# A change to a kernel

A Trainium2 kernel in raw Bass. Each change is traced through the code before it is run; then its result is given, and at the end why.

## The inputs

From the reference program:

~~~python
D_MODEL = 1024
BATCH = 1
SEQ = 1024
DEPTH = 1
DEC_BATCH = 8
DEC_SEQ = 8
PAST_LEN = 1024
PAGE_SIZE = 128
DIL_GROUPS = ((128, 1), (512, 4), (2048, 16))
N_GROUPS = 3
N_SLOTS = 8
HEAD_DIM = 64
ATT_W = N_GROUPS * N_SLOTS * HEAD_DIM
ATT_OUT = N_SLOTS * HEAD_DIM
ROPE_THETA = 10000.0
BAND_BLOCK = 128
D_CONV = D_MODEL
CONV_WIDTH = 3
PEER_HEADS = 8
PEER_N_KEYS = 128
PEER_N_EXPERTS = PEER_N_KEYS * PEER_N_KEYS
PEER_D_KEY = 256
PEER_TOPK = 16
PEER_CHUNK = 128
LN_EPS = 1e-5
DEEPNORM_ALPHA = (2.0 * DEPTH) ** 0.25
DEEPNORM_BETA = (8.0 * DEPTH) ** -0.25
N_IN = 3 * ATT_W + 3 * D_CONV + 2 * D_MODEL
NEG_INF = -1e30
kernel_name = "dilated_conv_peer_hybrid_step"
~~~

The reference program's inputs, by name, type and shape:

~~~text
x_prompt: float32 [1, 1024, 1024]
x_sample: float32 [8, 8, 1024]
cache_kv_w128: float32 [1, 8, 128, 2, 8, 64]
cache_kv_w512: float32 [1, 8, 512, 2, 8, 64]
cache_kv_w2048: float32 [1, 8, 1024, 2, 8, 64]
state_conv: float32 [1, 8, 2, 1024]
w_in: float32 [1, 1024, 9728]
conv_w: float32 [1, 3, 1024]
w_branch_attn: float32 [1, 512, 1024]
w_branch_conv: float32 [1, 1024, 1024]
w_out: float32 [1, 1024, 1024]
ln1_g: float32 [1, 1024]
ln1_b: float32 [1, 1024]
peer_w_q: float32 [1, 1024, 2048]
peer_keys_1: float32 [1, 128, 128]
peer_keys_2: float32 [1, 128, 128]
peer_u: float32 [1, 16384, 1024]
peer_v: float32 [1, 16384, 1024]
ln2_g: float32 [1, 1024]
ln2_b: float32 [1, 1024]
~~~

## The kernel

This version passes the check below. Parts that the changes do not touch are left out, as marked.

~~~python
import math
from contextlib import ExitStack
from dataclasses import dataclass
import numpy as np
import concourse.bass as bass
from concourse import mybir
from concourse.alu_op_type import AluOpType as ALU
ACT = mybir.ActivationFunctionType
F32 = mybir.dt.float32
F32R = mybir.dt.float32r
BF16 = mybir.dt.bfloat16
U32 = mybir.dt.uint32
AX = mybir.AxisListType
P = 128
D = 1024
KD = D // P
# ... lines 17 to 19 left out
T = SEQ + NS
NT = (T + P - 1) // P
PT = SEQ // P
SLOTS, HD, NG = 8, 64, 3
AW = SLOTS * HD
ATT_W = NG * AW
SP = SLOTS // 2
# ... lines 27 to 31 left out
HEADS, KEYS, TOPK = 8, 128, 16
# ... lines 33 to 36 left out
TA = GTILES * P
TB = T - TA
NST = 2 * DB
CS = NST + 3
# ... lines 41 to 55 left out
LATE = Half("B", GTILES, NT - GTILES, TA, TB, ((0, TB // 2), (TB // 2, TB // 2)), SEQ - TA)
# ... lines 57 to 62 left out
def split3(pe, out, lh, ll, rh, rl, first, last):
    pe.matmul(out, lh, rh, start=first, stop=False)
    pe.matmul(out, lh, rl, start=False, stop=False)
    return pe.matmul(out, ll, rh, start=False, stop=last)
def prompt_attn(nc, io, k):
    W3 = NG * P
    NC = 4
# ... lines 70 to 73 left out
    NU = len(units)
# ... lines 75 to 93 left out
    with ExitStack() as c:
        def sb(n, s, d=F32):
            return c.enter_context(nc.sbuf_tensor(n, s, d))
        def sem(n):
            return nc.alloc_semaphore(n)
# ... lines 99 to 104 left out
        tmp = sb("rope_tmp", [P, 2, W3])
# ... lines 106 to 109 left out
        with nc.sbuf_tensor("w_parts_k", [P, 2, KD, W3], F32R) as w2:
# ... lines 111 to 115 left out
        ps = c.enter_context(nc.psum_tensor("a_ps", [P, 8, 512], F32))
# ... lines 117 to 154 left out
        def _(sp):
# ... lines 156 to 166 left out
            def keep_rows(s, which, buf):
                for g in range(NG):
                    first = (SEQ - min(GROUPS[g][0], SEQ)) // P
                    cols = slice(g * P, (g + 1) * P)
# ... lines 171 to 252 left out
                st = mine[:, 0, where, h] if kind == "N" else mine[:, 1, r_tile(where), h]
# ... lines 254 to 339 left out
                st = mine[:, 0, where, h] if kind == "N" else mine[:, 1, r_tile(where), h]
# ... lines 341 to 347 left out
                dst = O[:, 0, where] if kind == "N" else O[:, 1, r_tile(where)]
# ... lines 349 to 439 left out
                q = where if kind == "N" else r_tile(where)
# ... lines 441 to 585 left out
def conv_gates(nc, io, k, half, y0, rows):
    UNITS = (0, 2, 1, 3, 4)
    NU, NC, N = len(UNITS), len(half.chunks), half.n
# ... lines 589 to 592 left out
    with ExitStack() as c:
        def sb(n, s, d=F32):
            return c.enter_context(nc.sbuf_tensor(n + half.name, s, d))
        def sem(n):
            return nc.alloc_semaphore(n + half.name)
# ... lines 598 to 605 left out
        ps = c.enter_context(nc.psum_tensor("c_ps" + half.name, [P, 8, 512], F32))
# ... lines 607 to 787 left out
def branches(nc, io, k, half, y0, rows):
    KW = SP + KD
    NC, N = len(half.chunks), half.n
    at_row = spread(y0, rows, [1] * KD)
    with ExitStack() as c:
        def sb(n, s, d=F32):
            return c.enter_context(nc.sbuf_tensor(n + half.name, s, d))
        def sem(n):
            return nc.alloc_semaphore(n + half.name)
# ... lines 797 to 804 left out
        ps = c.enter_context(nc.psum_tensor("r_ps" + half.name, [P, 8, 512], F32))
# ... lines 806 to 810 left out
        cols = slice(half.lo, half.lo + N)
# ... lines 812 to 899 left out
class Norm:
    def __init__(self, nc, c, name, gain, bias, affine):
        def sb(n, s):
            return c.enter_context(nc.sbuf_tensor(f"{name}_{n}", s, F32))
        def sem(n):
            return nc.alloc_semaphore(f"{name}_{n}")
# ... lines 906 to 919 left out
    def stats(self, dve, x, n, update):
        y = self.y[:n, x]
        dve.scalar_tensor_tensor(out=y, in0=self.res[:n, x], scalar=ALPHA, in1=update, op0=ALU.mult,
                                 op1=ALU.add).then_inc(self.summed, 1)
# ... lines 924 to 933 left out
    def scale(self, dve, t, x, n):
# ... lines 935 to 937 left out
        dve.scalar_tensor_tensor(out=self.y[:n, x], in0=self.y[:n, x], scalar=self.rstd[:n, x:x + 1], in1=self.bias[:n],
                                 op0=ALU.mult, op1=ALU.add).then_inc(self.ready, 1)
def mix_ln1(nc, io, k, half, y0, rows):
    TL = half.tiles
    at_row = spread(y0, rows, [1] * TL)
    with ExitStack() as c:
        def sb(n, s, d=F32):
            return c.enter_context(nc.sbuf_tensor(n + half.name, s, d))
        def sem(n):
            return nc.alloc_semaphore(n + half.name)
# ... lines 948 to 963 left out
        N = Norm(nc, c, "n1" + half.name, io["ln1_g"], io["ln1_b"], affine)
        ml = sb("m_l", [P, 2, KD, P], F32R)
        ps = c.enter_context(nc.psum_tensor("m_ps" + half.name, [P, 2, 2, D], F32))
# ... lines 967 to 974 left out
        hh, hl = k["h" + half.name + "h"], k["h" + half.name + "l"]
# ... lines 976 to 983 left out
        def _(sp):
            def load_residual(i):
                if i >= 2:
                    sp.wait_ge(N.summed, i - 1)
                sp.dma_start(N.res[:n_of(i), i % 2], x_rows(i)).then_inc(res_in[i % 2], 16)
# ... lines 989 to 992 left out
        def _(act):
# ... lines 994 to 1001 left out
            for kk in range(KD):
                act.wait_ge(wraw_in[kk], 16 * (1 if half is EARLY else 2))
                act.activation(wh[:, kk], wraw[:, kk], ACT.Copy).then_inc(w_hi, 1)
            act.wait_ge(N.eps_ready, 1)
            def turned(i):
                n = n_of(i)
                act.wait_ge(h_turned, i + 1)
                act.activation(hh[:, :, i * P:i * P + n], ps[:, 1, i % 2].rearrange("p (j n) -> p j n", j=KD)[:, :, :n],
                               ACT.Copy).then_inc(ht_hi, 1)
# ... lines 1011 to 1019 left out
        def _(dve):
            N.start(dve)
            def split(i):
                x, n = i % 2, n_of(i)
                dve.wait_ge(m_hi, i + 1)
                for part in range(2):
                    rng = slice(part * KD // 2, (part + 1) * KD // 2)
# ... lines 1027 to 1029 left out
            for kk in range(KD):
                dve.wait_ge(w_hi, kk + 1)
                dve.tensor_tensor(wl[:, kk], wraw[:, kk], wh[:, kk].bitcast(F32), ALU.subtract).then_inc(w_lo, 1)
            def turned(i):
                n = n_of(i)
                cols = slice(i * P, i * P + n)
                dve.wait_ge(ht_hi, i + 1)
                dve.tensor_tensor(hl[:, :, cols], ps[:, 1, i % 2].rearrange("p (j n) -> p j n", j=KD)[:, :, :n],
                                  hh[:, :, cols].bitcast(F32), ALU.subtract).then_inc(ht_lo, 1)
            for i in range(TL):
# ... lines 1040 to 1049 left out
                if i == 0:
                    dve.wait_ge(N.consts, 32)
# ... lines 1052 to 1057 left out
        def _(pool):
            for i in range(TL):
                x, n = i % 2, n_of(i)
                at = (half.first + i) * P
                pool.wait_ge(N.ready, i + 1)
                pool.dma_start(io["s_h"][at:at + n], N.y[:n, x]).then_inc(h_out[x], 16)
# ... lines 1064 to 1068 left out
        def _(pe):
            def turn(i):
                x, n = i % 2, n_of(i)
                pe.wait_ge(N.ready, i + 1)
# ... lines 1073 to 1077 left out
            for i in range(TL):
                x, n = i % 2, n_of(i)
                pe.wait_ge(m_lo, i + 1)
                if i >= 2:
                    pe.wait_ge(N.summed, i - 1)
                for a in range(2):
                    for kk in range(KD):
                        if i == a == 0:
                            pe.wait_ge(w_lo, kk + 1)
# ... lines 1087 to 1093 left out
def retrieve_early(nc, io, k):
    half = EARLY
    K = TOPK
    TL, N = half.tiles, half.n
# ... lines 1098 to 1107 left out
    with ExitStack() as c:
        def sb(n, s, d=F32):
            return c.enter_context(nc.sbuf_tensor(n, s, d))
        def sem(n):
            return nc.alloc_semaphore(n)
# ... lines 1113 to 1129 left out
        hot = sb("q_hotA", [P, 2, TL, K, K])
# ... lines 1131 to 1134 left out
        ex, tot, rtot = sb("exA", [P, 2, TL, K]), sb("totA", [P, TL]), sb("rtotA", [P, TL])
        count, one, tick = sb("count16A", [P, K]), sb("oneA", [P, 1]), sb("q_tickA", [P, 1])
        sel, eidf = sb("selA", [P, 3, TL, P]), sb("eid_fA", [P, TL, P])
# ... lines 1138 to 1141 left out
        hh, hl = k["hAh"], k["hAl"]
        ps = c.enter_context(nc.psum_tensor("q_psA", [P, 8, 512], F32))
# ... lines 1144 to 1203 left out
        def _(act):
            def split_w(h, x):
# ... lines 1206 to 1210 left out
                act.activation(wh[:, x], raw[:, x], ACT.Copy).then_inc(w_hi, 1)
            def query(h, x):
# ... lines 1213 to 1218 left out
                act.activation(qh[:, x], ps[:, QB_AT], ACT.Copy).then_inc(q_hi, 1)
            def scores(h):
                if h >= 2:
                    act.wait_ge(topped, h - 1)
                for x in range(2):
                    act.wait_ge(s_ready, 2 * h + x + 1)
                    act.activation(s1[:, h % 2, x], ps[:, SC_AT].rearrange("p (t n) -> p t n", n=P),
                                   ACT.Copy).then_inc(s_copied, 1)
            def weights(h):
                act.wait_ge(e_ready, h + 1)
                act.activation(ex[:, h % 2], ex[:, h % 2], ACT.Exp).then_inc(e_done, 1)
            def one_hot(h, x):
# ... lines 1231 to 1233 left out
                act.activation(hot[:, x], hot[:, x], ACT.Relu, bias=one[:], scale=-1.0).then_inc(hot_ready, 1)
            def copy_queries(b):
# ... lines 1236 to 1239 left out
                for h in range(2):
                    rng = slice(h * HD, (h + 1) * HD)
# ... lines 1242 to 1244 left out
                act.activation(KT[:, :, P:P + NEW], st[:, 1], ACT.Copy).then_inc(st_done, 1)
# ... lines 1246 to 1250 left out
            def copy_probs(b):
# ... lines 1252 to 1256 left out
                act.activation(PTs[:NEW, CT], ps[:NEW, 5, P:2 * P], ACT.Copy).then_inc(pt_done, 1)
            def copy_out(b):
# ... lines 1259 to 1262 left out
                act.activation(O[:], ps[:, 5, 2 * P:3 * P], ACT.Copy, scale=rden[:]).then_inc(o_copied, 1)
            def keep(b):
                act.wait_ge(o_turned, b + 1)
                for h in range(2):
                    rng = slice(h * HD, (h + 1) * HD)
# ... lines 1268 to 1273 left out
            act.activation(kh[:], ps[:, SC_AT, :2 * P].rearrange("p (x n) -> p x n", x=2), ACT.Copy).then_inc(keys_hi, 1)
# ... lines 1275 to 1304 left out
        def _(pool):
            def split_w(h, x):
# ... lines 1307 to 1309 left out
                pool.tensor_tensor(wl[:, x], raw[:, x], wh[:, x].bitcast(F32), ALU.subtract).then_inc(w_lo, 1)
            def query(h, x):
                pool.wait_ge(q_hi, 2 * h + x + 1)
                pool.tensor_tensor(ql[:, x], qf[:], qh[:, x].bitcast(F32), ALU.subtract).then_inc(q_lo, 1)
            def distances(h):
# ... lines 1315 to 1317 left out
                for x in range(2):
                    pool.tensor_tensor(hot[:, x], hlf[:, h % 2, x].unsqueeze(3).to_broadcast([P, TL, K, K]),
                                       count[:].unsqueeze(1).unsqueeze(1).to_broadcast([P, TL, K, K]),
                                       ALU.subtract).then_inc(dist_ready, 1)
            def look_up(h, x):
# ... lines 1323 to 1326 left out
                pool.tensor_tensor(hot[:, x, :, :, :K // 2], hot[:, x, :, :, :K // 2], hot[:, x, :, :, K // 2:],
                                   ALU.add).then_inc(looked_up, 1)
# ... lines 1329 to 1346 left out
        def _(dve):
# ... lines 1348 to 1350 left out
            dve.tensor_tensor(kl[:], ps[:, SC_AT, :2 * P].rearrange("p (x n) -> p x n", x=2), kh[:].bitcast(F32),
                              ALU.subtract).then_inc(keys_lo, 1)
# ... lines 1353 to 1367 left out
            def pairs(h):
# ... lines 1369 to 1378 left out
                dve.tensor_tensor(ex[:, p], sc[:], sc[:, :, 0:1].to_broadcast([P, TL, K]), ALU.subtract).then_inc(e_ready, 1)
# ... lines 1380 to 1390 left out
                dve.tensor_tensor(hlf[:, p, 1], posf[:, 0], first[:], ALU.subtract).then_inc(pos_ready, 1)
# ... lines 1392 to 1439 left out
        def _(pe):
# ... lines 1441 to 1448 left out
            def key_scores(h):
                for x in range(2):
# ... lines 1451 to 1455 left out
                    for t in range(TL):
                        cols = slice(t * P, (t + 1) * P)
# ... lines 1458 to 1491 left out
            def weigh_values(b):
# ... lines 1493 to 1496 left out
                for j in range(CT + 1):
                    for s in range(SP):
                        cols = slice(s * P, (s + 1) * P)
                        w, x = (PTs, V[:, j, cols]) if j < CT else (PTs[:NEW], new[:, 2, cols])
# ... lines 1501 to 1515 left out
            for i in range(HEADS + 1):
                if i < HEADS:
# ... lines 1518 to 1526 left out
                    turn(i + 1)
                if i < HEADS:
# ... lines 1529 to 1534 stand in the diff
    TL, N = half.tiles, half.n
    FULL = half.prompt // P
    NU = 2 * HEADS
    with ExitStack() as c:
        def sb(n, s, d=F32):
            return c.enter_context(nc.sbuf_tensor(n + half.name, s, d))
        def sem(n):
            return nc.alloc_semaphore(n + half.name)
# ... lines 1543 to 1546 left out
        qf = sb("q_full", [P, N])
        qh, ql = sb("q_h", [P, 2, N], F32R), sb("q_l", [P, 2, N], F32R)
# ... lines 1549 to 1554 left out
        hot = sb("q_hot", [P, 2, TL, K, K])
        sc = sb("best", [P, TL, K])
        pos, posf = sb("best_pos", [P, 3, TL, K], U32), sb("best_pos_f", [P, 3, TL, K])
        first = sb("row_first", [P, TL, K])
        hlf = sb("pos_parts_f", [P, 2, 2, TL, K])
        ex, tot, rtot = sb("ex", [P, 2, TL, K]), sb("tot", [P, TL]), sb("rtot", [P, TL])
# ... lines 1561 to 1567 stand in the diff
        w_hi, w_lo = sem("q_w_hi"), sem("q_w_lo")
        q_ready = sem("q_ready")
        q_hi, q_lo = sem("q_hi"), sem("q_lo")
        s_ready = sem("q_s_ready")
        s_copied = sem("q_s_copied")
        topped = sem("topped")
        e_ready, e_done = sem("e_ready"), sem("e_done")
        hot_free = sem("q_hot_free")
# ... lines 1576 to 1586 stand in the diff
            for i in (HEADS - 2, HEADS - 1):
                query(i, i % 2, i < HEADS - 1)
                choose(i - 2, i % 2)
            choose(HEADS - 2, 0)
            choose(HEADS - 1, 1)
        w_view = io["peer_w_q"][0].rearrange("(k p) (h x c) -> x h p k c", p=P, x=2, c=P)
        @block.sync
        def _(sp):
# ... lines 1595 to 1604 stand in the diff
            act.sem_inc(q_hi, NC)
            act.wait_ge(keys_turned, 1)
            act.activation(kh[:], ps[:, 7, :2 * P].rearrange("p (x n) -> p x n", x=2), ACT.Copy).then_inc(keys_hi, 1)
# ... lines 1608 to 1613 stand in the diff
                        act.wait_ge(q_ready, h * (2 * NC) + (x * NC + y + 1 + 2 * NC))
                        act.wait_ge(s_ready, h * 2 + (x + 1))
                        act.wait_ge(q_lo, h * (2 * NC) + (x * NC + y + 1))
                        act.activation(qf[:, a:a + w], ps[:, y, :w], ACT.Copy)
# ... lines 1618 to 1623 stand in the diff
                    act.activation(s1[:NS, p, x, FULL], ps[:NS, 4, :P], ACT.Copy).then_inc(s_copied, 1)
            def exp(h, p):
                act.wait_ge(e_ready, h + 1)
                act.activation(ex[:, p], ex[:, p], ACT.Exp).then_inc(e_done, 1)
            def one_hot(h):
                for x in range(2):
                    act.wait_ge(dist_ready, h * 2 + (x + 1))
                    act.activation(hot[:, x], hot[:, x], ACT.Square)
                    act.drain()
                    act.activation(hot[:, x], hot[:, x], ACT.Relu, bias=one[:], scale=-1.0).then_inc(hot_ready, 1)
            act.wait_ge(one_ready, 1)
            for x in range(2):
                split_w(0, x)
# ... lines 1637 to 1642 stand in the diff
            pool.sem_inc(w_lo, 2)
            pool.sem_inc(q_lo, NC)
            pool.memset(one[:], 1.0).then_inc(one_ready, 1)
            def split_w(h, x):
                pool.wait_ge(w_hi, h * 2 + (x + 1))
                pool.tensor_tensor(wl[:, x], raw[:, x], wh[:, x].bitcast(F32), ALU.subtract).then_inc(w_lo, 1)
            def queries(h, more=True):
                for x in range(2):
                    for y, (a, w) in enumerate(half.chunks):
                        pool.wait_ge(q_hi, h * (2 * NC) + (x * NC + y + 1 + NC))
                        pool.tensor_tensor(ql[:, x, a:a + w], qf[:, a:a + w], qh[:, x, a:a + w].bitcast(F32),
# ... lines 1654 to 1659 stand in the diff
                for x in range(2):
                    pool.tensor_tensor(hot[:, x], hlf[:, p, x].unsqueeze(3).to_broadcast([P, TL, K, K]),
                                       count[:].unsqueeze(1).unsqueeze(1).to_broadcast([P, TL, K, K]),
                                       ALU.subtract).then_inc(dist_ready, 1)
                for x in range(2):
                    pool.wait_ge(hot_ready, h * 2 + (x + 1))
                    pool.tensor_tensor(hot[:, x], hot[:, x], ixf[:, p, x].unsqueeze(2).to_broadcast([P, TL, K, K]),
                                       ALU.mult)
                    pool.drain()
                    pool.tensor_tensor(hot[:, x, :, :, :K // 2], hot[:, x, :, :, :K // 2], hot[:, x, :, :, K // 2:],
                                       ALU.add).then_inc(looked_up, 1)
# ... lines 1671 to 1681 left out
        def _(dve):
# ... lines 1683 to 1687 left out
            dve.tensor_tensor(kl[:], ps[:, 7, :2 * P].rearrange("p (x n) -> p x n", x=2), kh[:].bitcast(F32),
                              ALU.subtract).then_inc(keys_lo, 1)
# ... lines 1690 to 1700 left out
            def top(h, p):
# ... lines 1702 to 1706 left out
                for row, rows, cols, at in ((0, A, K, 0), (A, K - A, B, A * K)):
                    m = dve.tensor_tensor(cand[:, :, at:at + rows * cols].rearrange("p t (a b) -> p t a b", b=cols),
                                          v[:, 0, :, row:row + rows].unsqueeze(3).to_broadcast([P, TL, rows, cols]),
                                          v[:, 1, :, :cols].unsqueeze(2).to_broadcast([P, TL, rows, cols]), ALU.add)
# ... lines 1711 to 1715 left out
                dve.tensor_tensor(ex[:, p], sc[:], sc[:, :, 0:1].to_broadcast([P, TL, K]), ALU.subtract).then_inc(e_ready, 1)
# ... lines 1717 to 1721 left out
                dve.scalar_tensor_tensor(hlf[:, p, 0], posf[:, 2], float(A * K // B - A), posf[:, 1], ALU.subtract, ALU.max)
                dve.drain()
                dve.tensor_scalar(first[:], hlf[:, p, 0], float(B), float(A * K - A * B), ALU.mult, ALU.add)
# ... lines 1725 to 1727 left out
                dve.tensor_tensor(hlf[:, p, 1], posf[:, 0], first[:], ALU.subtract).then_inc(pos_ready, 1)
            def finish(h, p):
                dve.wait_ge(e_done, h + 1)
                dve.tensor_reduce(tot[:], ex[:, p], AX.X, ALU.add)
# ... lines 1732 to 1749 stand in the diff
            top(HEADS - 1, 1)
            finish(HEADS - 2, 0)
            for y in range(y0 + first_rows, y0 + first_rows + last_rows):
                row_step(dve, k, y)
            finish(HEADS - 1, 1)
        @block.tensor
        def _(pe):
            pe.sem_inc(q_ready, 2 * NC)
            pe.sem_inc(s_ready, 2)
            pe.wait_ge(consts, 48)
            for x in range(2):
# ... lines 1761 to 1767 stand in the diff
                        pe.wait_ge(q_hi, h * (2 * NC) + (x * NC + y + 1))
                        for kk in range(KD):
# ... lines 1770 to 1775 stand in the diff
                        n = rows_of(half.first + t)
# ... lines 1777 to 1782 stand in the diff
    NB = TB // GB
    NTB = LATE.tiles
    NGR = GB // GT
    RB = 4
    with ExitStack() as c:
        def sb(n, s, d=F32):
            return c.enter_context(nc.sbuf_tensor(n, s, d))
        def sem(n):
            return nc.alloc_semaphore(n)
        sel = k["sel"]
        selT = sb("selT", [P, 3, TB])
        count = sb("count", [P, P])
        hot = sb("hot", [P, RB, 2, GT, P])
        blk = sb("gate_block", [P, 2, P, GB])
        ps = c.enter_context(nc.psum_tensor("g_ps", [P, 8, 512], F32))
# ... lines 1798 to 1807 left out
        def _(sp):
            sp.dma_start(count[:], io["c_count"]).then_inc(count_in, 16)
            for e in range(2):
                sp.dma_start(k["u_raw"][:, e], io["peer_uT"][e]).then_inc(k["u_in"][e], 16)
# ... lines 1812 to 1817 left out
        def _(act):
            for y in range(NTB):
                n = rows_of(LATE.first + y)
                act.wait_ge(t_ready, y + 1)
                act.activation(selT[:, :, y * P:y * P + n], ps[:, 4 + y % 2, :3 * P].rearrange("p (w n) -> p w n", w=3)[:, :, :n],
                               ACT.Copy).then_inc(t_done, 1)
            act.wait_ge(count_in, 16)
            act.activation(ps[:, 6, :P], count[:], ACT.Copy).then_inc(count_ready, 1)
            def copy(i):
# ... lines 1827 to 1830 left out
                act.activation(blk[:, 1 - b % 2, :, at * GT:(at + 1) * GT].rearrange("p i t -> p t i"),
                               ps[:, i % RB].rearrange("p (t i) -> p t i", t=GT), ACT.Copy).then_inc(g_done, 1)
# ... lines 1833 to 1853 left out
        def _(pe):
            for y in range(NTB):
# ... lines 1856 to 1858 left out
                for w in range(3):
                    m = pe.transpose(ps[:, 4 + y % 2, w * P:w * P + n], sel[:n, w, y], k["ident"][:n, :n])
                m.then_inc(t_ready, 1)
            for i in range(NGRP):
# ... lines 1863 to 1865 left out
                for y in range(GT):
                    m = pe.matmul(ps[:, i % RB, y * P:(y + 1) * P], hot[:, i % RB, 0, y], hot[:, i % RB, 1, y],
                                  start=True, stop=True)
                m.then_inc(g_ready, 1)
def experts(nc, io, k, y0):
    GE = 8
    NGE = KEYS // GE
    NSL = 2 * KD
    NPAIR = KEYS // 2
    NB = TB // GB
    CW = TB // 2
    CS = GE + 2
    VR, VS = 4, 3
    at_row = spread(y0, NSTEP - y0, ([5] * GE + [3] * NSL) * NGE)
    with ExitStack() as c:
        def sb(n, s, d=F32):
            return c.enter_context(nc.sbuf_tensor(n, s, d))
        def sem(n):
            return nc.alloc_semaphore(n)
        sb("u_place", [P, 2, D])
        uraw, vraw = k["u_raw"], sb("v_raw", [P, VR, 4 * P])
        uh, ul = sb("u_h", [P, 2, D], F32R), sb("u_l", [P, 2, D], F32R)
        vh, vl = sb("v_h", [P, VS, 4 * P], F32R), sb("v_l", [P, VS, 4 * P], F32R)
        ch, cl = sb("coef_h", [P, CS, TB], F32R), sb("coef_l", [P, CS, TB], F32R)
        gate = sb("x_gate", [P, 2, NB, 2, GB])
# ... lines 1891 to 1897 stand in the diff
        a_ready = sem("a_ready")
        gelu_done = sem("gelu_done")
        c_full, c_hi, c_done = sem("c_full"), sem("c_hi"), sem("c_done")
# ... lines 1901 to 1903 left out
        u_view, v_view = io["peer_uT"], io["peer_vQ"]
        g_view = io["s_g"].rearrange("i p b n -> i p (b n)")
# ... lines 1906 to 1916 stand in the diff
                if p >= 2:
                    sp.wait_ge(c_full, 2 * p - 2)
# ... lines 1919 to 1941 left out
            for g in range(-1, NGE):
# ... lines 1943 to 1945 left out
                        move_tiles(slot)
                        slot += 1
# ... lines 1948 to 1953 stand in the diff
                        move_tiles(slot)
                        slot += 1
            sp.wait_ge(k["f_out"], 16 * GTILES)
# ... lines 1957 to 1973 stand in the diff
                if e >= CS:
                    act.wait_ge(o_ready, NSL * ((e - CS) // GE + 1))
                act.activation(ch[:, e % CS], tmp[:, e % 2], ACT.Copy).then_inc(c_hi, 1)
            def split_v(n):
# ... lines 1978 to 1982 left out
                act.activation(vh[:, n % VS], vraw[:, n % VR], ACT.Copy).then_inc(v_hi, 1)
# ... lines 1984 to 1991 left out
            for g in range(-1, NGE):
# ... lines 1993 to 1998 left out
                for j in range(GE):
                    e = GE * g + GE + 2 + j
                    if e <= KEYS:
# ... lines 2002 to 2004 left out
                    if e < KEYS:
# ... lines 2006 to 2012 left out
            for r in range(y0 + RING, NSTEP):
                fetch_rows(pool, k, io, r)
# ... lines 2015 to 2024 stand in the diff
                dve.wait_ge(v_hi, n + 1)
                dve.tensor_tensor(vl[:, n % VS], vraw[:, n % VR], vh[:, n % VS].bitcast(F32), ALU.subtract).then_inc(v_lo, 1)
            def coefs(e):
# ... lines 2028 to 2034 stand in the diff
                dve.wait_ge(c_hi, e + 1)
                dve.tensor_tensor(cl[:, e % CS], tmp[:, e % 2], ch[:, e % CS].bitcast(F32), ALU.subtract).then_inc(c_done, 1)
            def add(g, d):
                n = g * KD + d
                out = acc[:, d].rearrange("p (y n) -> p y n", y=2)
                new = ps[:, 4 + 2 * (n % 2):6 + 2 * (n % 2), :CW]
# ... lines 2041 to 2043 left out
                else:
                    dve.tensor_tensor(out, new, out, ALU.add).then_inc(o_added, 1)
# ... lines 2046 to 2056 left out
            for g in range(-1, NGE):
                if g >= 0:
                    for m in range(NSL):
                        if 1 <= m < NSL - 2:
                            split_v(g * NSL + m + 2)
                        if m >= 2 and m % 2 == 0:
                            add(g, m // 2 - 1)
                        rows(slot)
                        slot += 1
                    add(g, KD - 1)
                for j in range(GE):
                    e = GE * g + GE + 2 + j
                    if e <= KEYS:
                        coef_rest(e - 1)
                    if e < KEYS:
# ... lines 2072 to 2075 left out
                    if g < NGE - 1:
                        rows(slot)
                        slot += 1
# ... lines 2079 to 2091 stand in the diff
            def values(g, m):
                n, d, half = g * NSL + m, g * KD + m // 2, m % 2
                if m == 0:
                    pe.wait_ge(c_done, GE * (g + 1))
# ... lines 2096 to 2098 left out
                for y in range(2):
                    for b in range(4):
                        s, cols = (GE * g + 4 * half + b) % CS, slice(y * CW, (y + 1) * CW)
                        o = split3(pe, ps[:, 4 + 2 * (d % 2) + y, :CW], vh[:, n % VS, b * P:(b + 1) * P],
                                   vl[:, n % VS, b * P:(b + 1) * P], ch[:, s, cols], cl[:, s, cols],
# ... lines 2104 to 2107 left out
            for g in range(-1, NGE):
# ... lines 2109 to 2111 left out
                for j in range(GE):
                    if GE * g + GE + 2 + j < KEYS:
                        activations(GE * g + GE + 2 + j)
def ln2_out(nc, io, k):
    ORDER = tuple(range(GTILES, NT)) + tuple(range(GTILES))
    NY = 4
    with ExitStack() as c:
        def sb(n, s):
            return c.enter_context(nc.sbuf_tensor(n, s, F32))
        def sem(n):
            return nc.alloc_semaphore(n)
# ... lines 2123 to 2127 left out
        ps = c.enter_context(nc.psum_tensor("f_ps", [P, NY, D], F32))
# ... lines 2129 to 2134 left out
        def _(sp):
            for i, t in enumerate(ORDER):
# ... lines 2137 to 2140 left out
                if i == 0:
                    sp.dma_start(gain[:], io["ln2_g"].to_broadcast([P, D])).then_inc(consts, 16)
                    sp.dma_start(bias[:], io["ln2_b"].to_broadcast([P, D])).then_inc(consts, 16)
        @block.tensor
        def _(pe):
            pe.wait_ge(alpha_ready, 1)
            for i, t in enumerate(ORDER):
# ... lines 2148 to 2151 left out
                for a in range(2):
                    cols = slice(a * 512, (a + 1) * 512)
# ... lines 2154 to 2162 left out
        def _(dve):
# ... lines 2164 to 2172 left out
            def finish(i):
# ... lines 2174 to 2177 left out
                dve.scalar_tensor_tensor(out=H[:n, t], in0=ps[:n, i % NY], scalar=mv[:n, x, 0:1], in1=gain[:n],
                                         op0=ALU.subtract, op1=ALU.mult).then_inc(centred, 1)
                dve.drain()
                dve.scalar_tensor_tensor(out=H[:n, t], in0=H[:n, t], scalar=rstd[:n, x:x + 1], in1=bias[:n],
                                         op0=ALU.mult, op1=ALU.add).then_inc(done, 1)
# ... lines 2183 to 2205 left out
def program(nc, io, phases=99):
    def scratch(name, shape):
        io[name] = nc.dram_tensor(name, shape, F32).ap()
    scratch("s_qkv", (3, NG, DB, DS, AW))
    scratch("s_att", (SP, P, T))
    scratch("s_v", (SP, SEQ, 2 * P))
    scratch("s_stat", (SP, 2, SEQ, 4))
    scratch("s_gate", (2, KD, P, T))
# ... lines 2214 to 2219 stand in the diff
             "u_tail": c.enter_context(nc.sbuf_tensor("u_tail", [P, KD, 2], F32)),
             "cache_moved": c.enter_context(nc.semaphore("cache_moved"))}
        with ExitStack() as alias:
            for part in "hl":
                k["mB" + part] = alias.enter_context(nc.sbuf_tensor("merged_B" + part, [P, KD, TB], F32))
        for part in "hl":
            k["xB" + part] = k["hB" + part] = c.enter_context(nc.sbuf_tensor("tokens_B" + part, [P, KD, TB], F32R))
        ROWS = (("u_row", [P, RING, D], F32), ("v_row", [P, RING, D], F32), ("f_row", [P, D], F32),
                ("h_row", [P, 2, D], F32), ("gsel", [P, NROW], F32),
                ("dots", [P, 2, HB], F32), ("gelud", [P, 2, HB], F32), ("g_coef", [P, 2, HB], F32))
        words = sum(math.prod(shape[1:]) for _, shape, _ in ROWS)
        k["rows_words"], k["rows_rest"] = words, words - (KD + 3) * D
# ... lines 2232 to 2238 left out
        for n, count in (("urow_in", RING), ("vrow_in", RING), ("hrow_in", 2), ("u_in", 2)):
            k[n] = [nc.alloc_semaphore(f"{n}{x}") for x in range(count)]
        k["w_out"] = {}
        with ExitStack() as early:
            early.enter_context(nc.sbuf_tensor("before_w_out_A", [P, words + 2 * KD * TA], F32))
            k["w_out"]["A"] = early.enter_context(nc.sbuf_tensor("w_out_A", [P, KD, D], F32))
        with ExitStack() as early:
            early.enter_context(nc.sbuf_tensor("before_w_out_B", [P, words + 2 * KD * TB + (SP + KD) * P], F32))
            k["w_out"]["B"] = early.enter_context(nc.sbuf_tensor("w_out_B", [P, KD, D], F32))
# ... lines 2248 to 2263 left out
        with ExitStack() as alias:
            for part in "hl":
                k["mA" + part] = alias.enter_context(nc.sbuf_tensor("merged_A" + part, [P, KD, TA], F32))
# ... lines 2267 to 2275 left out
        c.enter_context(nc.sbuf_tensor("rows_place", [P, words], F32))
# ... lines 2277 to 2280 left out
        with ExitStack() as ret:
            k["sel"] = ret.enter_context(nc.sbuf_tensor("sel", [P, 3, LATE.tiles, P], F32))
            ret.enter_context(nc.sbuf_tensor("acc_rest", [P, KD * TB - 3 * LATE.tiles * P], F32))
            k["u_raw"] = ret.enter_context(nc.sbuf_tensor("u_raw", [P, 2, D], F32))
# ... lines 2285 to 2302 left out
def shape_constants():
# ... lines 2304 to 2319 left out
    cols = []
# ... lines 2321 to 2338 left out
    arrays, io = {}, {}
# ... lines 2340 to 2342 left out
        io[name] = nc.dram_tensor(f"in_{name}_dram", a.shape, _mybir.dt.from_np(a.dtype), kind="ExternalInput").ap()
# ... lines 2344 to 2361 left out
        io[name] = nc.dram_tensor(f"in_{name}_dram", a.shape, _mybir.dt.from_np(a.dtype), kind="ExternalInput").ap()
    for name, shape in _OUTS:
        io[name] = nc.dram_tensor(f"out_{name}_dram", shape, _mybir.dt.float32, kind="ExternalOutput").ap()
# ... lines 2365 to 2367 left out
~~~

## The check

Each version is built for the chip and then run in the instruction-level simulator with its race detector on. The run must end, and the outputs must be finite and agree with the reference within bounds. A version can fail by a data race, a semaphore race, a deadlock, NaN or inf, wrong values, a read of memory that it has not written, or a refusal by the build. The simulator fills memory that was never written with NaN and refuses most reads of bytes that still belong to an earlier tile. The race detector takes semaphore waits and drains, with what follows from them, as order. Queue order serves between TensorE's matmuls and transposes, except in the row-tile case below; on another engine it does not order a compute instruction's write after an earlier compute instruction's read, whatever the distance. It also counts as data races, when nothing orders them, two engines on one PSUM bank and 32-partition quadrant, reads included; two matmuls from different row tiles of one tiling mode into one bank and quadrant; and two Pool instructions in which different Q7 cores both read or both write the same 16 partitions, the cores being counted from each operand's start partition. A wait on an engine's compute instruction covers its earlier compute instructions. Most reads of SBUF or PSUM bytes last written under another tensor's name are refused, padding included.

## Change 1, to the kernel above

~~~diff
--- before.py
+++ after.py
@@ -1529,6 +1529,7 @@
                     key_scores(i)
                 if i >= 1:
                     turn_out(i - 1)
+MADE = tuple(range(9, KEYS, 8))
 def retrieve(nc, io, k, half, y0, first_rows, last_rows):
     K = TOPK
     NC = len(half.chunks)
@@ -1561,7 +1562,10 @@
         count, one, tick = sb("count16", [P, K]), sb("one", [P, 1]), sb("q_tick", [P, 1])
         sel = k["sel"]
         hh, hl = k["h" + half.name + "h"], k["h" + half.name + "l"]
+        uh, ul = sb("early_u_h", [P, D], F32R), sb("early_u_l", [P, D], F32R)
+        made = sb("made", [P, 2, N])
         ps = c.enter_context(nc.psum_tensor("q_ps" + half.name, [P, 8, 512], F32))
+        NM = len(MADE)
         consts = sem("q_consts")
         keys_turned, keys_hi, keys_lo = sem("keys_turned"), sem("keys_hi"), sem("keys_lo")
         raw_in = [sem(f"q_raw_in{x}") for x in range(2)]
@@ -1576,11 +1580,16 @@
         one_ready = sem("one_ready")
         pos_ready = sem("pos_ready")
         dist_ready, hot_ready, looked_up = sem("dist_ready"), sem("q_hot_ready"), sem("looked_up")
+        early_u_in = [sem(f"early_u_in{x}") for x in range(2)]
+        early_u_hi, early_u_lo = sem("early_u_hi"), sem("early_u_lo")
+        early_ready, early_gelu, made_out = sem("early_ready"), sem("early_gelu"), sem("made_out")
         block = c.enter_context(nc.Block(no_gpsimd_drain=True))
+        def block_at(h, x):
+            return 2 * (h - 1) + x
         def over_heads(eng, query, choose):
             query(0, 0, True)
             query(1, 1, True)
-            with eng.Fori(0, (HEADS - 4) // 2) as q:
+            for q in range((HEADS - 4) // 2):
                 for p in range(2):
                     query(q * 2 + (p + 2), p, True)
                     choose(q * 2 + p, p)
@@ -1595,10 +1604,25 @@
             sp.dma_start(keys[:, 0], io["peer_keys_1"][0]).then_inc(consts, 16)
             sp.dma_start(keys[:, 1], io["peer_keys_2"][0]).then_inc(consts, 16)
             sp.dma_start(count[:], io["c_count"][:, :K]).then_inc(consts, 16)
-            with sp.Fori(0, HEADS) as h:
+            def load_early_u(i):
+                if i >= 2:
+                    sp.wait_ge(early_u_lo, i - 1)
+                sp.dma_start(k["u_raw"][:, i % 2], io["peer_uT"][MADE[i]]).then_inc(early_u_in[i % 2], 16)
+            def store_made(i):
+                sp.wait_ge(early_gelu, i + 1)
+                sp.dma_start(io["s_made"][i], made[:, i % 2]).then_inc(made_out, 16)
+            for h in range(HEADS):
                 for x in range(2):
                     sp.wait_ge(w_lo, h * 2 + (x + 1))
                     sp.dma_start(raw[:, x], w_view[x, h]).then_inc(raw_in[x], 16)
+                    if h >= 1:
+                        load_early_u(block_at(h, x))
+                        if h >= 2:
+                            store_made(block_at(h, x) - 2)
+            load_early_u(NM - 1)
+            for i in range(NM - 3, NM):
+                store_made(i)
+            sp.wait_ge(made_out, 16 * NM)
         @block.scalar
         def _(act):
             act.sem_inc(s_copied, 1)
@@ -1608,6 +1632,17 @@
             def split_w(h, x):
                 act.wait_ge(raw_in[x], (h + 1) * 16)
                 act.activation(wh[:, x], raw[:, x], ACT.Copy).then_inc(w_hi, 1)
+            def early_split(i):
+                act.wait_ge(early_u_in[i % 2], 16 * (i // 2 + 1))
+                if i >= 1:
+                    act.wait_ge(early_ready, i)
+                act.activation(uh[:], k["u_raw"][:, i % 2], ACT.Copy).then_inc(early_u_hi, 1)
+            def early_gelus(i):
+                act.wait_ge(early_ready, i + 1)
+                if i >= 2:
+                    act.wait_ge(made_out, 16 * (i - 1))
+                act.activation(made[:, i % 2].rearrange("p (y n) -> p y n", y=2), ps[:, 5:7, :N // 2],
+                               ACT.Gelu).then_inc(early_gelu, 1)
             def sides(h, p, more=True):
                 for x in range(2):
                     for y, (a, w) in enumerate(half.chunks):
@@ -1618,6 +1653,11 @@
                         act.activation(qh[:, x, a:a + w], ps[:, y, :w], ACT.Copy).then_inc(q_hi, 1)
                     if more:
                         split_w(h + 1, x)
+                    if h >= 1:
+                        early_gelus(block_at(h, x))
+                        early_split(block_at(h, x) + 1)
+                    elif x == 1:
+                        early_split(0)
                     act.wait_ge(topped, h + 1)
                     act.wait_ge(s_ready, h * 2 + (x + 3))
                     act.activation(s1[:, p, x, :FULL], ps[:, 3].rearrange("p (t n) -> p t n", n=P), ACT.Copy)
@@ -1637,6 +1677,7 @@
             row_gelus(act, k, y0, y0 + first_rows)
             over_heads(act, sides,
                        lambda i, p: (exp(i, p), one_hot(i)))
+            early_gelus(NM - 1)
             row_gelus(act, k, y0 + first_rows, y0 + first_rows + last_rows)
         @block.gpsimd
         def _(pool):
@@ -1654,6 +1695,13 @@
                                            ALU.subtract).then_inc(q_lo, 1)
                     if more:
                         split_w(h + 1, x)
+                    if h >= 1:
+                        early_split(block_at(h, x) + 1)
+                    elif x == 1:
+                        early_split(0)
+            def early_split(i):
+                pool.wait_ge(early_u_hi, i + 1)
+                pool.tensor_tensor(ul[:], k["u_raw"][:, i % 2], uh[:].bitcast(F32), ALU.subtract).then_inc(early_u_lo, 1)
             def look_up(h, p):
                 pool.wait_ge(pos_ready, h + 1)
                 pool.wait_ge(hot_free, h + 1)
@@ -1732,18 +1780,18 @@
                 dve.drain()
                 dve.reciprocal(rtot[:], tot[:])
                 dve.drain()
-                dve.tensor_tensor(sel[:, 2, :, bass.ds(h * K, K)], ex[:, p],
+                dve.tensor_tensor(sel[:, 2, :, h * K:(h + 1) * K], ex[:, p],
                                   rtot[:].unsqueeze(2).to_broadcast([P, TL, K]), ALU.mult)
                 dve.wait_ge(looked_up, h * 2 + 2)
                 dve.memset(tick[:], 0.0)
                 for x in range(2):
-                    dve.tensor_reduce(sel[:, x, :, bass.ds(h * K, K)], hot[:, x, :, :, :K // 2], AX.X, ALU.add)
+                    dve.tensor_reduce(sel[:, x, :, h * K:(h + 1) * K], hot[:, x, :, :, :K // 2], AX.X, ALU.add)
                 dve.drain()
                 dve.sem_inc(hot_free, 1)
             for y in range(y0, y0 + first_rows):
                 row_step(dve, k, y)
             top(0, 0)
-            with dve.Fori(0, (HEADS - 2) // 2) as q:
+            for q in range((HEADS - 2) // 2):
                 for p in range(2):
                     top(q * 2 + (p + 1), 1 - p)
                     finish(q * 2 + p, p)
@@ -1761,7 +1809,18 @@
                 m = pe.transpose(ps[:, 7, x * P:(x + 1) * P], keys[:, x], k["ident"][:])
             m.then_inc(keys_turned, 1)
             pe.wait_ge(keys_lo, 1)
-            with pe.Fori(0, HEADS) as h:
+            def early_activations(i):
+                pe.wait_ge(early_u_lo, i + 1)
+                if i >= 1:
+                    pe.wait_ge(early_gelu, i)
+                for y in range(2):
+                    for kk in range(KD):
+                        cols = slice(kk * P, (kk + 1) * P)
+                        rng = slice(y * N // 2, (y + 1) * N // 2)
+                        m = split3(pe, ps[:, 5 + y, :N // 2], uh[:, cols], ul[:, cols], hh[:, kk, rng], hl[:, kk, rng],
+                                   kk == 0, kk == KD - 1)
+                m.then_inc(early_ready, 1)
+            for h in range(HEADS):
                 for x in range(2):
                     pe.wait_ge(w_lo, h * 2 + (x + 3))
                     for y, (a, w) in enumerate(half.chunks):
@@ -1770,6 +1829,8 @@
                             m = split3(pe, ps[:, y, :w], wh[:, x, kk], wl[:, x, kk], hh[:, kk, a:a + w],
                                        hl[:, kk, a:a + w], kk == 0, kk == KD - 1)
                         m.then_inc(q_ready, 1)
+                    if h >= 1:
+                        early_activations(block_at(h, x))
                     pe.wait_ge(q_lo, h * (2 * NC) + ((x + 2) * NC))
                     pe.wait_ge(s_copied, h * 2 + (x + 1))
                     for t in range(TL):
@@ -1777,6 +1838,7 @@
                         m = split3(pe, ps[:n, 3 + t // 4, (t % 4) * P:(t % 4 + 1) * P], qh[:, x, t * P:t * P + n],
                                    ql[:, x, t * P:t * P + n], kh[:, x], kl[:, x], True, True)
                     m.then_inc(s_ready, 1)
+            early_activations(NM - 1)
 GB = 64
 GT = 4
 def build_gates(nc, io, k):
@@ -1891,7 +1953,8 @@
         tmp = sb("x_tmp", [P, 2, TB])
         acc = k["acc"]
         ps = c.enter_context(nc.psum_tensor("e_ps", [P, 8, 512], F32))
-        u_in = k["u_in"]
+        u_in, made_in = k["u_in"], sem("made_in")
+        nth = {e: n for n, e in enumerate(e for e in range(KEYS) if e not in MADE)}
         v_in = [sem(f"v_in{x}") for x in range(VR)]
         gate_in = [sem(f"xg_in{x}") for x in range(2)]
         u_hi, u_lo = sem("u_hi"), sem("u_lo")
@@ -1906,11 +1969,16 @@
         @block.sync
         def _(sp):
             def load_u(e):
-                if e >= KEYS:
+                if e not in nth:
                     return
-                if e >= 2:
-                    sp.wait_ge(u_lo, e - 1)
-                sp.dma_start(uraw[:, e % 2], u_view[e]).then_inc(u_in[e % 2], 16)
+                n = nth[e]
+                if n >= 2:
+                    sp.wait_ge(u_lo, n - 1)
+                sp.dma_start(uraw[:, n % 2], u_view[e]).then_inc(u_in[n % 2], 16)
+            def load_made(e):
+                if e in MADE:
+                    sp.wait_ge(c_done, e - 1)
+                    sp.dma_start(tmp[:, e % 2], io["s_made"][MADE.index(e)]).then_inc(made_in, 16)
             def load_gate(p):
                 if p >= NPAIR:
                     return
@@ -1948,6 +2016,7 @@
                 for j in range(GE):
                     e = GE * g + GE + 2 + j
                     load_u(e + 2)
+                    load_made(e + 1)
                     if j % 2 == 0:
                         load_gate(e // 2 + 1)
                     if g < NGE - 1:
@@ -1957,17 +2026,21 @@
         @block.scalar
         def _(act):
             def split_u(e):
-                if e >= KEYS:
+                if e not in nth:
                     return
-                act.wait_ge(u_in[e % 2], 16 * (e // 2 + 1))
-                if e >= 2:
-                    act.wait_ge(a_ready, e - 1)
-                act.activation(uh[:, e % 2], uraw[:, e % 2], ACT.Copy).then_inc(u_hi, 1)
+                n = nth[e]
+                act.wait_ge(u_in[n % 2], 16 * (n // 2 + 1))
+                if n >= 2:
+                    act.wait_ge(a_ready, n - 1)
+                act.activation(uh[:, n % 2], uraw[:, n % 2], ACT.Copy).then_inc(u_hi, 1)
             def gelu(e):
-                act.wait_ge(a_ready, e + 1)
+                if e not in nth:
+                    return
+                n = nth[e]
+                act.wait_ge(a_ready, n + 1)
                 if e >= 2:
                     act.wait_ge(c_done, e - 1)
-                act.activation(tmp[:, e % 2].rearrange("p (y n) -> p y n", y=2), ps[:, 2 * (e % 2):2 * (e % 2) + 2, :CW],
+                act.activation(tmp[:, e % 2].rearrange("p (y n) -> p y n", y=2), ps[:, 2 * (n % 2):2 * (n % 2) + 2, :CW],
                                ACT.Gelu).then_inc(gelu_done, 1)
             def coef_hi(e):
                 act.wait_ge(c_full, e + 1)
@@ -2015,10 +2088,11 @@
         @block.vector
         def _(dve):
             def split_u(e):
-                if e >= KEYS:
+                if e not in nth:
                     return
-                dve.wait_ge(u_hi, e + 1)
-                dve.tensor_tensor(ul[:, e % 2], uraw[:, e % 2], uh[:, e % 2].bitcast(F32), ALU.subtract).then_inc(u_lo, 1)
+                n = nth[e]
+                dve.wait_ge(u_hi, n + 1)
+                dve.tensor_tensor(ul[:, n % 2], uraw[:, n % 2], uh[:, n % 2].bitcast(F32), ALU.subtract).then_inc(u_lo, 1)
             def split_v(n):
                 if n >= NGE * NSL:
                     return
@@ -2028,7 +2102,10 @@
                 p, w = divmod(e, 2)
                 if w == 0:
                     dve.wait_ge(gate_in[p % 2], 16 * (p // 2 + 1))
-                dve.wait_ge(gelu_done, e + 1)
+                if e in MADE:
+                    dve.wait_ge(made_in, 16 * (MADE.index(e) + 1))
+                else:
+                    dve.wait_ge(gelu_done, nth[e] + 1)
                 t3 = tmp[:, w].rearrange("p (b t) -> p b t", t=GB)
                 dve.tensor_tensor(t3, t3, gate[:, p % 2, :, w], ALU.mult).then_inc(c_full, 1)
             def coef_rest(e):
@@ -2079,13 +2156,16 @@
         @block.tensor
         def _(pe):
             def activations(e):
-                pe.wait_ge(u_lo, e + 1)
-                if e >= 2:
-                    pe.wait_ge(gelu_done, e - 1)
+                if e not in nth:
+                    return
+                n = nth[e]
+                pe.wait_ge(u_lo, n + 1)
+                if n >= 2:
+                    pe.wait_ge(gelu_done, n - 1)
                 for y in range(2):
                     for kk in range(KD):
                         cols = slice(kk * P, (kk + 1) * P)
-                        m = split3(pe, ps[:, 2 * (e % 2) + y, :CW], uh[:, e % 2, cols], ul[:, e % 2, cols],
+                        m = split3(pe, ps[:, 2 * (n % 2) + y, :CW], uh[:, n % 2, cols], ul[:, n % 2, cols],
                                    k["hBh"][:, kk, y * CW:(y + 1) * CW], k["hBl"][:, kk, y * CW:(y + 1) * CW],
                                    kk == 0, kk == KD - 1)
                 m.then_inc(a_ready, 1)
@@ -2214,6 +2294,7 @@
     scratch("s_h", (T, D))
     scratch("s_g", (KEYS // 2, P, TB // GB, 2 * GB))
     scratch("s_f", (TA, D))
+    scratch("s_made", (len(MADE), P, TB))
     with ExitStack() as c:
         k = {"ident": c.enter_context(nc.sbuf_tensor("ident", [P, P], F32)),
              "eid": c.enter_context(nc.sbuf_tensor("eid", [P, NROW], U32)),
~~~

### Trace

1. Hunks in order.
- MADE = 9, 17, ..., 121, which is (121-9)/8+1 = 15 experts, so NM = 15.
- `retrieve`: new SBUF `early_u_h`, `early_u_l` (4 KiB each) and `made` [P,2,N]; new semaphores `early_u_in[2]`, `early_u_hi/lo`, `early_ready`, `early_gelu`, `made_out`; the Fori loops become Python ranges.
- Sync: loads `u_raw` slot i%2, stores `made` to `s_made`.
- Scalar: `early_split`, `early_gelus` on banks 5 and 6. Pool: `early_split` into `ul`. Vector: `bass.ds` becomes slices. Tensor: `early_activations` into banks 5 and 6.
- `experts`: indices become `nth[e]`; new `made_in`; `load_made` into `tmp[:, e % 2]`.
- `program`: DRAM scratch `s_made` (15, P, TB).

2. Do the block indices cover 0..14? `block_at(h,x)` = 2(h-1)+x gives 0 for (1,0) and 13 for (7,1); block 14 comes from `early_split(block_at(h, x) + 1)` at (7,1), `load_early_u(NM - 1)`, `early_activations(NM - 1)` and `early_gelus(NM - 1)`. Stores: 0 at (2,0), 11 at (7,1), then 12, 13, 14. All fifteen occur once.

3. Unrolling: `for q in range((HEADS - 4) // 2)` is 2 trips, so heads 0, 1, 2..5, 6, 7, as before. The waits were already absolute in h, and `h >= 1` now has a Python int. `sel[..., h*K:(h+1)*K]` addresses the same columns as `bass.ds`.

4. PSUM: `ps[:, 3]` holds FULL prompt tiles of 128 columns and the last goes to bank 4, so FULL is 4 and LATE has 512 prompt rows. Row tile 4 gives 5 tiles. Queries use banks 0 and 1, scores 3 and 4, keys 7, so 5 and 6 are new territory. A half of N must fit one bank: it is the chunk width TB//2 that already fits. PE refills 5 and 6 for block i after `pe.wait_ge(early_gelu, i)`, and Scalar reads them after `early_ready >= i+1`. No two engines meet there.

5. `uh`, `ul`, `u_raw`. Scalar writes `uh` for block i after `early_ready >= i`; that PE increment itself follows `early_u_lo >= i`, so Pool's read of the old `uh` is covered too. Pool writes `ul` after `early_u_hi >= i+1`, hence after PE read the old `ul`. The load of `u_raw[i%2]` waits `early_u_lo >= i-1`, so block i-2 was split by both engines. `early_u_in` is one semaphore per slot, and load i+2 into a slot is issued only after block i was split, hence after its load was waited for. These waits are unambiguous. Operands: Pool touches only SBUF; Scalar reads PSUM and writes SBUF; both are allowed.

6. Does the sync queue deadlock? (1,0): wait `w_lo >= 3` (seed 2 plus Pool's first split), raw, load 0. (1,1): raw, load 1. Scalar reaches `early_split(0)` at head 0, x=1, after `split_w(1,1)`, whose raw load is already issued. (2,0): raw, load 2 needs `early_u_lo >= 1`, store 0 needs `early_gelu >= 1`; Scalar's gelu 0 follows `split_w(2,0)`, whose raw was issued just before. (2,1): raw, load 3 needs `early_u_lo >= 2`, store 1 needs gelu 1, which follows `split_w(2,1)`. At the end, load 14 needs `early_u_lo >= 13`, and it precedes stores 12..14. Every wait looks backward; no cycle.

7. `made` slots. Gelu i overwrites slot i%2, last read by store i-2, and waits `act.wait_ge(made_out, 16 * (i - 1))`. One semaphore serves all stores. Can that count be reached by anything except stores 0..i-2 in full? For i = 2 the wait is 16. Store 0 is issued at (2,0) after `early_gelu >= 1`; store 1 at (2,1) after `early_gelu >= 2`. Between them sync waits on `w_lo`, `early_u_lo >= 2` and `early_gelu >= 2`, none of which follows from store 0 finishing: gelu 1 has no `made_out` wait because i >= 2 is false.

8. Is store 1 perhaps held back until gelu 2 has passed its wait? The reverse: in `sides(2, ...)` Scalar runs `split_w(3, 0)` first, waiting `raw_in[0] >= 64`, and sync issues that raw load at (3,0), after store 1. So store 1 is always issued before Scalar gets to `wait made_out >= 16`, with store 0 perhaps still in flight. Increments of both stores then feed the same count.

9. Does queue order rescue it, both being on sync? The Trainium skill's DMA page says completion is not FIFO per issuing engine, and that two DMAs in flight on one semaphore can satisfy a wait for the first with the second's engine increments; it asks for one semaphore per in-flight slot. So 16 may be, say, 9 from store 0 and 7 from store 1, while store 0 still reads `made[:, 0]`.

10. Middle trip, i = 8: the wait is 112, stores 0..6. Store 7 is issued after gelu 7, whose wait of 96 covers at best stores 0..5; stores 6 and 7 overlap. Last, i = 14: the wait is 208; store 13 needs only gelu 13, so 12 and 13 overlap. It recurs each trip. The final `sp.wait_ge(made_out, 16 * NM)` covers all stores and is sound.

11. `made_in` in `experts`: load e waits `c_done >= e-1`; the former load was for e-8, whose coefs already consumed it, so only one is in flight. For e = 9, `c_done >= 8` covers experts 0..7, so `tmp[:, 1]`, last used by 7, is free; it is issued at slot e = 8, where Vector does `coef_rest(7)`. Gelu 11 waits `c_done >= 10` before rewriting the slot. Sound.

12. `nth` renumbering: `a_ready`, `u_hi`, `u_lo`, `gelu_done` advance once per unmade expert, slots and banks use n%2, and waits use n. Experts 0 and 1, loaded in `build_gates`, keep n = 0, 1. `c_hi`, `c_full`, `c_done` stay per e. Coherent.

13. Space: `retrieve` grows by 8192 bytes plus `made`; the total cannot be formed from the printed lines. The call site is left out, as is the total semaphore count.

14. Weighing: values, banks, `u_raw` and deadlock checks close. What stays open is `made_out`: consecutive stores are in flight together, and gelu i waits on an intermediate count that either can supply, from i = 2 on every schedule. A resulting overwrite of `made` under a running store is a secondary data race. The forecast is a semaphore race reported at the `made_out` wait; the residual chance of passing rests on the detector taking same-queue stores as ordered.

Verdict before the run: it fails with a semaphore race (chance of passing: 14 in 100).

### Result

The version failed with a semaphore race.

~~~text
SemaphoreRace: Activation (I-18546) waits for semaphore $199 made_outB >= 192, which can be met by SP (I-18144) (incremented it to 192) and also by SP (I-18148) (incremented it to 208): on hardware the wait may pass after either.
~~~

## Trying a fix

Steps 7 to 10 found it. The wait `made_outB >= 192` is gelu 13's `16 * (i - 1)`; SP's I-18144 (to 192) is store 11 and I-18148 (to 208) store 12, both in flight. Each store must follow its predecessor's completion; waiting on sync needs no new semaphore.

~~~diff
--- before.py
+++ after.py
@@ -1611,4 +1611,6 @@
             def store_made(i):
                 sp.wait_ge(early_gelu, i + 1)
+                if i >= 1:
+                    sp.wait_ge(made_out, 16 * i)
                 sp.dma_start(io["s_made"][i], made[:, i % 2]).then_inc(made_out, 16)
             for h in range(HEADS):
~~~

Store i is now issued only after `made_out` holds the full 16 * i, so its increments follow every increment that gelu i + 1 counts, and gelu i's count of 16 * (i - 1) means stores 0 to i - 2 are complete. The new wait looks only at stores already issued, so it adds no cycle, and neither space nor semaphores grow. The remaining risk is a fault in the renumbered `experts` that the first stop hid. Chance of passing: 88 in 100.

The patched version passed the check.

The pass confirms that waiting for `16 * i` before store i closes the race; the patched version was not run on a chip. "Each store must follow its predecessor's completion" is too strong: one count per slot would also do. The patch therefore adds more order than needed and gives up the overlap of consecutive stores, which by the printed lines only stores 11 to 14 had, while the double-buffered `made` and all early experts stay.

## Why change 1 failed

The deciding rule is on the Trainium skill's DMA page: two DMAs in flight on one semaphore can satisfy a wait for the first with increments of the second. Before the change there were no `made` stores and no `made_out`, so nothing here needed protection. A chip could be harmed: gelu 13 may overwrite `made[:, 1]` while store 11 still reads it (not run).

The trace in hindsight. The forecast was right. The rule in step 9 and the last trip in step 10 decided it. Step 14's "from i = 2 on every schedule" is false, and so are the words on which it rests: step 7's claim that none of sync's waits follows from store 0 finishing, step 8's "with store 0 perhaps still in flight", step 9's split of the count 16 between stores 0 and 1, and step 10's "stores 6 and 7 overlap" and "It recurs each trip". For i = 2 to 12, store i - 1 is issued after gelu i - 1, which follows a `split_w` that waits for a `raw` load issued after store i - 2. Both DMAs have 128 partitions outermost and so run on the same 16 engines, and each engine's increment for the `raw` load lands after its increment for that store. So store i - 2 has landed before store i - 1 is issued, and the waits 16 to 176 are safe; 192 is the first that is not, as the message has it. Step 8's ordering through `split_w` holds for i = 2, but not at i = 13: head 7 runs with `more` false, so no `split_w` wait on a later raw load precedes that wait. The middle and last waits, 112 and 208, are computed correctly, but only the last is exposed. Step 14's secondary overwrite of `made` is closed in the patched version. Its pass, with `made_in`, the renumbering and the space unchanged, supports steps 11 and 12 and settles step 13's open total.

To carry over. When a change adds double-buffered DMA stores that count on one semaphore, check whether a store that the wait does not count can be issued before the wait has passed and before the stores it counts have landed; if it can, the count does not show which store has landed, and a semaphore for each slot, or a wait of that store for the ones counted, would cure it. Look at the last iterations separately, since waits that gave the order in the middle may be missing there.
